# A change to a kernel

A Trainium2 kernel in Tile. Each change is traced through the code before it is run; then its result is given, and at the end why.

## The inputs

From the reference program:

~~~python
D_MODEL = 1024
BATCH = 1
SEQ = 512
DEPTH = 1
SB_HEADS = 8
SB_HEAD_DIM = 64
SB_WIDTH = SB_HEADS * SB_HEAD_DIM
Q_BLOCK = 128
CONV_WIDTH = D_MODEL // 2
CONV_K = 3
MEM_LEN = 256
MEM_HEADS = 4
MEM_HEAD_DIM = D_MODEL // MEM_HEADS
FFN_HIDDEN = -(-8 * D_MODEL // (3 * 256)) * 256
EPS = 1e-6
IN_SPLITS = (SB_WIDTH, SB_WIDTH, SB_WIDTH, CONV_WIDTH, CONV_WIDTH, CONV_WIDTH, D_MODEL, D_MODEL)
IN_WIDTH = sum(IN_SPLITS)
kernel_name = "hybrid_stickbreak_shortconv_memxattn_swiglu"
_drawn_inputs = setup_inputs
def setup_inputs(seed: int = 0) -> dict:
    key = jax.random.key(seed)
    ks = jax.random.split(key, 20)
    f32 = jnp.float32
    def w(k, shape, fan_in):
        return jax.random.normal(k, shape, f32) * (fan_in ** -0.5)
    def gain(k, shape):
        return 1.0 + 0.05 * jax.random.normal(k, shape, f32)
    return {
        "x": jax.random.normal(ks[0], (BATCH, SEQ, D_MODEL), f32),
        "mem": jax.random.normal(ks[1], (BATCH, MEM_LEN, D_MODEL), f32),
        "norm_mix": gain(ks[2], (DEPTH, D_MODEL)),
        "w_in": w(ks[3], (DEPTH, D_MODEL, IN_WIDTH), D_MODEL),
        "conv_w": w(ks[4], (DEPTH, CONV_K, CONV_WIDTH), CONV_K),
        "w_branch_a": w(ks[5], (DEPTH, SB_WIDTH, D_MODEL), SB_WIDTH),
        "w_branch_b": w(ks[6], (DEPTH, CONV_WIDTH, D_MODEL), CONV_WIDTH),
        "w_mix_out": w(ks[7], (DEPTH, D_MODEL, D_MODEL), D_MODEL),
        "norm_mem_q": gain(ks[8], (DEPTH, D_MODEL)),
        "norm_mem_kv": gain(ks[9], (DEPTH, D_MODEL)),
        "w_mem_q": w(ks[10], (DEPTH, D_MODEL, D_MODEL), D_MODEL),
        "w_mem_kv": w(ks[11], (DEPTH, D_MODEL, 2 * D_MODEL), D_MODEL),
        "w_mem_o": w(ks[12], (DEPTH, D_MODEL, D_MODEL), D_MODEL),
        "norm_ffn": gain(ks[13], (DEPTH, D_MODEL)),
        "w_ffn_in": w(ks[14], (DEPTH, D_MODEL, 2 * FFN_HIDDEN), D_MODEL),
        "w_ffn_out": w(ks[15], (DEPTH, FFN_HIDDEN, D_MODEL), FFN_HIDDEN),
        "norm_final": gain(ks[16], (D_MODEL,)),
    }
def setup_inputs(seed=0):
    import zlib
    import numpy as np
    out = dict(_drawn_inputs(seed))
    spreads = {}
    factors = {'norm_mem_q': 8.0, 'norm_mem_kv': 8.0, 'norm_ffn': 8.0}
    for name, (base, spread) in spreads.items():
        noise = np.random.default_rng([zlib.crc32(name.encode()), seed]).standard_normal(out[name].shape)
        drawn = base * np.exp(spread * noise) if base else spread * noise
        out[name] = __import__('jax').numpy.asarray(drawn.astype(out[name].dtype))
    for name, factor in factors.items():
        out[name] = (out[name] * factor).astype(out[name].dtype)
    return out
~~~

## The kernel

This version passes the check below. Parts that the changes do not touch are left out, as marked.

~~~python
from contextlib import ExitStack
import concourse.bass as bass
import concourse.tile as tile
from concourse import mybir
from concourse.masks import make_identity
from concourse._compat import with_exitstack
F32 = mybir.dt.float32
F32R = mybir.dt.float32r
AF = mybir.ActivationFunctionType
ALU = mybir.AluOpType
P = 128
D = 1024
S = 512
KD = D // P
TT = S // P
HEADS = 8
HD = 64
SBW = HEADS * HD
MEM = 256
MT = MEM // P
MH = 4
HID = 2816
NF = HID // P
HS = S // 2
NJ = NF // 2
EPS = 1e-6
MEM_AT = (1, 3, 5, 7)
MEAN_AT = 13
EARLY = 2
WARM = 8
FIRST = 4
SUMS_AT = 1
SUMS_FIRST = 8
LIGHT = 3
BEHIND = 7
O_Q, O_K, O_V, O_U, O_GB, O_GC, O_A, O_B = 0, 512, 1024, 1536, 2048, 2560, 3072, 4096
@with_exitstack
def hybrid_layer(ctx: ExitStack, tc: tile.TileContext, xT_d, memT_d, cols_d, wv_d, win_d,
                 wbr_d, wmix_d, wmq_d, wmk_d, wmv_d, wmo_d, wfi_d, wfo_d, gfin_d, out):
    nc = tc.nc
    cpool = ctx.enter_context(tc.tile_pool(name="cpool", bufs=1))
    upool = ctx.enter_context(tc.tile_pool(name="upool", bufs=50))
    wpool = ctx.enter_context(tc.tile_pool(name="wpool", bufs=4))
    tpool = ctx.enter_context(tc.tile_pool(name="tpool", bufs=8))
    spool = ctx.enter_context(tc.tile_pool(name="spool", bufs=4))
    pmm = ctx.enter_context(tc.tile_pool(name="pmm", bufs=2, space=bass.MemoryType.PSUM))
    pz = ctx.enter_context(tc.tile_pool(name="pz", bufs=4, space=bass.MemoryType.PSUM))
    po = ctx.enter_context(tc.tile_pool(name="po", bufs=2, space=bass.MemoryType.PSUM))
    dpool = ctx.enter_context(tc.tile_pool(name="dpool", bufs=1, space=bass.MemoryType.DRAM))
    stick = ExitStack()
    lpool = stick.enter_context(tc.tile_pool(name="lpool", bufs=4))
    count = [0, 0]
    chain = []
    def nm(s):
        count[0] += 1
        return f"{s}{count[0]}"
    def unit(s, cols=512):
        return upool.tile([P, cols], F32R, tag="u", name=nm(s), padded_shape=[P, 512])
    def tmp(s, cols=512):
        return tpool.tile([P, cols], F32, tag="t", name=nm(s), padded_shape=[P, 512])
    def f(ap):
        return ap.bitcast(F32)
    def mmtile(s, pool=None, tag="mm"):
        return (pool or pmm).tile([P, 512], F32, tag=tag, name=nm(s))
    def ztile(s):
        return mmtile(s, pz, "z")
    def otile(s):
        return mmtile(s, po, "o")
    ident = cpool.tile([P, P], F32, tag="ident", name="ident")
    make_identity(nc, ident)
    neg_f = cpool.tile([P, P], F32, tag="neg_f", name="neg_f")
    nc.vector.memset(neg_f, -1.0)
    neg1 = cpool.tile([P, P], F32R, tag="neg1", name="neg1")
    nc.vector.tensor_copy(neg1, neg_f)
    tri_f = cpool.tile([P, P], F32, tag="tri_f", name="tri_f")
    nc.gpsimd.affine_select(out=tri_f, in_=neg_f, compare_op=ALU.is_ge, fill=0.0, base=0,
                            pattern=[[-1, P]], channel_multiplier=1)
    negtri = cpool.tile([P, P], F32R, tag="negtri", name="negtri")
    nc.vector.tensor_copy(negtri, tri_f)
    eps_t = cpool.tile([P, 1], F32, tag="eps_t", name="eps_t")
    nc.vector.memset(eps_t, EPS)
    nc.vector.memset(neg_f, 1.0 / D)
    mean_r = cpool.tile([P, P], F32R, tag="mean_r", name="mean_r")
    nc.vector.tensor_copy(mean_r, neg_f)
    exps, casts, lead, lows, loads = [], [], [], [], []
    def after(i, earlier):
        for e in earlier:
            tc.add_manual_dep(i.ins, e.ins.name, mybir.DependencyInfo(
                mybir.DependencyClass.NoSync, mybir.DependencyReason.DATA), reason="order")
    def log_exp_tables(last):
        i = nc.scalar.preload_act_table_set("natural_log_exp_and_others")
        after(i, [last])
        return [i]
    def rstd_of(var, n, s, tables=()):
        def new(t):
            return tmp(t, n) if n > TT else spool.tile([P, n], F32, tag=t, name=nm(t))
        v, y, a = new("rv"), new("ry"), new("ra")
        r = cpool.tile([P, n], F32, tag=s, name=nm(s))
        after(nc.scalar.activation(y, var, AF.Ln, bias=eps_t), tables)
        nc.vector.tensor_scalar(out=v, in0=var, scalar1=EPS, scalar2=None, op0=ALU.add)
        exps.append(nc.scalar.activation(y, y, AF.Exp, scale=-0.5))
        nc.vector.tensor_tensor(out=a, in0=y, in1=y, op=ALU.mult)
        nc.vector.scalar_tensor_tensor(out=a, in0=a, scalar=-0.5, in1=v, op0=ALU.mult,
                                       op1=ALU.mult)
        nc.vector.scalar_tensor_tensor(out=r, in0=a, scalar=1.5, in1=y, op0=ALU.add, op1=ALU.mult)
        return r
    def chained(i):
        after(i, chain[-1:])
        chain.append(i)
    def load_w(src, cols=P):
        k = D // cols
        raw = wpool.tile([P, D], F32, tag="wr", name=nm("wr"))
        i = nc.sync.dma_start(raw, src)
        loads.append(i)
        if count[1] < FIRST:
            count[1] += 1
            chained(i)
        hi = wpool.tile([P, k, cols], F32R, tag="wh", name=nm("wh"))
        lo = wpool.tile([P, k, cols], F32R, tag="wl", name=nm("wl"))
        h2, l2 = (t.rearrange("p k c -> p (k c)") for t in (hi, lo))
        after(nc.scalar.copy(h2, raw), lead[-1:])
        lows.append(nc.vector.tensor_tensor(out=l2, in0=raw, in1=f(h2), op=ALU.subtract))
        return hi, lo
    def mm3(ps, a, b, start, stop, **kw):
        nc.tensor.matmul(ps, a[0], b[0], start=start, stop=False, **kw)
        nc.tensor.matmul(ps, a[0], b[1], start=False, stop=False, **kw)
        nc.tensor.matmul(ps, a[1], b[0], start=False, stop=stop, **kw)
    def gemm(ps, w, act, k0=0):
        n = len(act)
        for k in range(n):
            mm3(ps, (w[0][:, k0 + k, :], w[1][:, k0 + k, :]), act[k], k == 0, k == n - 1)
    def split(src, s, scale=None, cols=512):
        hi, lo = unit(s + "h", cols), unit(s + "l", cols)
        if scale is None:
            casts.append(nc.scalar.copy(hi, src))
            nc.vector.tensor_tensor(out=lo, in0=src, in1=f(hi), op=ALU.subtract)
        else:
            nc.scalar.activation(hi, src, AF.Copy, scale=scale)
            nc.vector.scalar_tensor_tensor(out=lo, in0=src, scalar=scale, in1=f(hi),
                                           op0=ALU.mult, op1=ALU.subtract)
        return hi, lo
    def squares_mean(acc, n):
        parts = unit("acch", n * P), unit("accl", n * P)
        nc.vector.tensor_copy(parts[0], acc)
        nc.vector.tensor_tensor(out=parts[1], in0=acc, in1=f(parts[0]), op=ALU.subtract)
        def mean(bank):
            vp = bank("varb")[:, :n * P]
            for i in range(2):
                nc.tensor.matmul(vp, mean_r, parts[i], start=i == 0, stop=i == 1)
            return vp
        def along(s, tables=(), bank=otile):
            vp = mean(bank)
            return rstd_of(vp, n * P, s, tables)
        def turned(s, tables=(), bank=otile):
            row = tmp("vrow")
            nc.scalar.copy(row[0:1, :n * P], mean(bank)[0:1, :])
            return rstd_of(turned_row(row[0:1, :n * P], n, "v" + s, nc.sync, nc.sync), n, s, tables)
        return along, turned
    def turned_row(row, n, s, store, load):
        d = dpool.tile([1, n * P], F32, tag="row" + s, name=nm("row"))
        store.dma_start(d, row)
        t = cpool.tile([P, n], F32, tag=s, name=nm(s))
        load.dma_start(t, d.rearrange("o (t p) -> p (o t)", p=P))
        return t
    xg, wv = [], []
    acc0 = tmp("acc")
    x_raw = [f(unit("xk")) for _ in range(KD)]
    w_raw = [f(unit("wk")) for _ in range(KD)]
    gcol = cpool.tile([P, 4 * KD + 3 * TT], F32, tag="gcol", name="gcol")
    first = nc.scalar.dma_start(gcol, cols_d)
    table = nc.scalar.preload_act_table_set("natural_log_exp_and_others")
    after(table, [first])
    for k in range(KD):
        xk, wk = x_raw[k], w_raw[k]
# ... lines 175 to 179 left out
    for _ in range(WARM):
        nc.tensor.matmul(warm, neg1, neg1[:, None, :].broadcast_to([P, S // P, P]), start=True,
                         stop=True)
    with tc.manual_schedule(engines={mybir.EngineType.Activation, mybir.EngineType.DVE}):
        for k in range(KD):
            xk, wk = x_raw[k], w_raw[k]
            if k > 0:
                xg.append(split(xk, "xg", g_mix[:, k:k + 1]))
            if k == 0:
                hi, lo = unit("wvh"), unit("wvl")
                nc.vector.tensor_copy(hi, wk)
                nc.vector.tensor_tensor(out=lo, in0=wk, in1=f(hi), op=ALU.subtract)
                wv.append((hi, lo))
                xg.append(split(xk, "xg", g_mix[:, k:k + 1]))
            else:
                wv.append(split(wk, "wv"))
            square = nc.scalar.activation(acc0 if k == 0 else xk, xk, AF.Square)
            if k > 0:
                nc.vector.tensor_tensor(out=acc0, in0=acc0, in1=xk, op=ALU.add)
        lead.append(square)
    mean0 = squares_mean(acc0, TT)
    def stacked(src, odd):
        u = unit("v").rearrange("p (a s d) -> p a s d", s=2, d=HD)
        hi, lo = u[:, :, odd, :], u[:, :, 1 - odd, :]
        src = src.rearrange("p (a b d) -> p a b d", b=2, d=HD)[:, :, odd, :]
        nc.scalar.copy(hi, src)
        nc.vector.tensor_tensor(out=lo, in0=src, in1=f(hi), op=ALU.subtract)
        return u
    vps = [ztile("v") for _ in range(TT)]
    for k in range(KD):
        terms = ((0, 0), (0, 1), (1, 0))
        for some in ((term,) for term in terms) if k == 0 else (terms,):
            for t in range(TT):
                sl = slice(t * P, (t + 1) * P)
                for a, b in some:
                    nc.tensor.matmul(vps[t], xg[k][a][:, sl], wv[k][b],
                                     start=k == 0 and (a, b) == (0, 0),
                                     stop=k == KD - 1 and a == 1)
    v = [[stacked(vps[t], h) for h in range(2)] for t in range(TT)]
    r0b = mean0[0]("r0b")
    r0 = turned_row(r0b[0:1, :], TT, "r0", nc.gpsimd, nc.gpsimd)
    def project(col):
        w = load_w(win_d[col // P])
        ps = mmtile("pr")
        gemm(ps, w, xg)
        return ps
    qs, ks = {}, {}
    HALVES = slice(0, HD), slice(HD, P)
    def qk_part(p, i):
        ps = project((O_Q, O_K)[i] + p * P)
        t = tmp("qk")
        nc.vector.scalar_tensor_tensor(out=t, in0=ps, scalar=(HD ** -0.5, 1.0)[i], in1=r0b,
                                       op0=ALU.mult, op1=ALU.mult)
        if i:
            ks[p] = [unit("k") for _ in range(2)]
            for h, hs in enumerate(HALVES):
                casts.append(nc.scalar.copy(ks[p][h][hs, :], t[hs, :]))
            for h, hs in enumerate(HALVES):
                nc.vector.tensor_tensor(out=ks[p][h][HALVES[1 - h], :], in0=t[hs, :],
                                        in1=f(ks[p][h][hs, :]), op=ALU.subtract)
            return
        qs[p] = [[unit("q") for _ in range(2)] for _ in range(2)]
        for h, hs in enumerate(HALVES):
            casts.append(nc.scalar.copy(qs[p][h][0][hs, :], t[hs, :]))
        for h, hs in enumerate(HALVES):
            hi, lo = qs[p][h]
            nc.vector.tensor_tensor(out=lo[hs, :], in0=t[hs, :], in1=f(hi[hs, :]),
                                    op=ALU.subtract)
        for part in range(2):
            for h, hs in enumerate(HALVES):
                q = f(qs[p][h][part])
                nc.sync.dma_start(q[HALVES[1 - h], :], q[hs, :])
    gates = {}
    def gate(m, j):
        ps = project((O_A, O_B)[j] + m * P)
        t = gates[m, j] = tmp("g")
        nc.vector.tensor_tensor(out=t, in0=ps, in1=r0b, op=ALU.mult)
    yb, held_t = [], [None]
    def conv(c, i):
        if i == 0:
            ps = project(O_GC + c * P)
            gc = held_t[0] = tmp("gc")
            nc.vector.tensor_tensor(out=gc, in0=ps, in1=r0b, op=ALU.mult)
        elif i == 1:
            ps = project(O_U + c * P)
            gc = held_t[0]
            cu = cpool.tile([P, S + 2], F32, tag="cu", name=nm("cu"), bufs=2)
            nc.gpsimd.memset(cu[:, 0:2], 0.0)
            nc.vector.tensor_tensor(out=cu[:, 2:], in0=ps, in1=r0b, op=ALU.mult)
            nc.vector.tensor_tensor(out=cu[:, 2:], in0=cu[:, 2:], in1=gc, op=ALU.mult)
            t = held_t[0] = tmp("cv")
            nc.vector.tensor_scalar(out=t, in0=cu[:, 2:],
                                    scalar1=cw[:, 2 * TT + c:2 * TT + c + 1],
                                    scalar2=None, op0=ALU.mult)
            for j in (1, 0):
                nc.vector.scalar_tensor_tensor(out=t, in0=cu[:, j:j + S],
                                               scalar=cw[:, j * TT + c:j * TT + c + 1],
                                               in1=t, op0=ALU.mult, op1=ALU.add)
        else:
            ps = project(O_GB + c * P)
            gb = tmp("gb")
            nc.vector.tensor_tensor(out=gb, in0=ps, in1=r0b, op=ALU.mult)
            nc.vector.tensor_tensor(out=gb, in0=gb, in1=held_t[0], op=ALU.mult)
            yb.append(split(gb, "y"))
    oT = []
    steps = [(p, kt) for p in range(TT) for kt in range(TT - 1, -1, -1)]
    zs, sp, av, ops = {}, {}, {}, {}
    def span(kt):
        return kt * P, S - kt * P
    def causal(t):
        t = t[:, :, :P]
        nc.gpsimd.affine_select(out=t, in_=t, compare_op=ALU.is_gt, fill=0.0, base=0,
                                pattern=[[0, t.shape[1]], [1, P]], channel_multiplier=-1)
    def heads_of(kt):
        return ((0, 1),) if kt >= TT - 2 else ((0,), (1,))
    def by_head(t, n):
        return t.rearrange("p (h c) -> p h c", c=n)
    rest, later = {}, {}
    def lsplit(t, n, tag, bufs):
        hi, lo = (lpool.tile([P, n], F32R, tag=tag, name=nm(tag), bufs=bufs) for _ in range(2))
        nc.scalar.copy(hi, t)
        nc.vector.tensor_tensor(out=lo, in0=t, in1=f(hi), op=ALU.subtract)
        return hi, lo
    def part_of(parts, hs, some, n):
        i = hs.index(some[0])
        return [t[:, i * n:(i + len(some)) * n] for t in parts]
    def scores(p, kt):
        c0, n = span(kt)
        keys = slice(kt * P, (kt + 1) * P)
        zs[p, kt] = []
        for hs in heads_of(kt):
            bank = ztile("z")
            zs[p, kt].append(bank)
            for i, h in enumerate(hs):
                for part in range(2):
                    nc.tensor.matmul(bank[:, i * n:(i + 1) * n], ks[p][h][:, keys],
                                     qs[p][h][part][:, c0:], start=i + part == 0, stop=part == 1,
                                     skip_group_check=True)
        for hs, bank in zip(heads_of(kt), zs[p, kt]):
            w = len(hs) * n
            z = bank[:, :w]
            e = tmp("e")[:, :w]
            nc.scalar.activation(e, z, AF.Abs)
            nc.scalar.activation(e, e, AF.Exp, scale=-1.0)
            nc.scalar.activation(e, e, AF.Ln, bias=1.0)
            nc.vector.scalar_tensor_tensor(out=e, in0=z, scalar=0.0, in1=e, op0=ALU.max,
                                           op1=ALU.add)
            causal(by_head(e, n))
            bufs = 4 // len(hs)
            sp[p, kt, hs] = lsplit(e, w, f"l{kt}", bufs)
            if kt == TT - 1:
                later[hs] = e
                rest[p, kt - 1, hs] = sp[p, kt, hs]
            elif kt > 0:
                t = by_head(e, n)[:, :, P:]
                before = heads_of(kt + 1)[0] if len(heads_of(kt + 1)) == 1 else hs
                old = by_head(part_of([later[before]], before, hs, n - P)[0], n - P)
                nc.vector.tensor_tensor(out=t, in0=t, in1=old, op=ALU.add)
                later[hs] = e
                rest[p, kt - 1, hs] = lsplit(e, w, f"r{kt}", bufs)
    def carried(p, kt, hs):
        n = span(kt + 1)[1]
        before = hs if (p, kt, hs) in rest else (0, 1)
        return [by_head(t, n) for t in part_of(rest[p, kt, before], before, hs, n)]
    def weights(p, kt):
        c0, n = span(kt)
        av[p, kt] = {}
        for hs, bank in zip(heads_of(kt), zs[p, kt]):
            w = len(hs) * n
            z = bank[:, :w]
            if kt < TT - 1:
                for part in carried(p, kt, hs):
                    nc.tensor.matmul(by_head(z, n)[:, :, P:], neg1, part, start=False, stop=False,
                                     skip_group_check=True)
            for part in sp[p, kt, hs]:
                nc.tensor.matmul(z, negtri, part, start=False, stop=True, skip_group_check=True)
            a = tmp("a")[:, :w]
            exps.append(nc.scalar.activation(a, z, AF.Exp))
            causal(by_head(a, n))
            ah, al = unit("ah")[:, :w], unit("al")[:, :w]
            r = r0[:, kt:kt + 1]
            nc.vector.tensor_scalar(out=ah, in0=a, scalar1=r, scalar2=None, op0=ALU.mult)
            nc.vector.scalar_tensor_tensor(out=al, in0=a, scalar=r, in1=f(ah), op0=ALU.mult,
                                           op1=ALU.subtract)
            for h in hs:
                av[p, kt][h] = part_of((ah, al), hs, (h,), n)
    def values(p, kt):
        c0 = span(kt)[0]
        if kt == TT - 1:
            ops[p] = [otile("o") for _ in range(2)]
        for h in range(2):
            w = v[kt][h][:, p, :, :]
            for i in range(2):
                nc.tensor.matmul(ops[p][h][:, c0:], w, av[p, kt][h][i],
                                 start=kt == TT - 1 and i == 0, stop=kt == 0 and i == 1,
                                 skip_group_check=True)
        if kt == 0:
            t = tmp("ot")
            for h in range(2):
                hs, other = (slice(j * HD, (j + 1) * HD) for j in (h, 1 - h))
                nc.scalar.copy(t[hs, :], ops[p][h][other, :])
                nc.vector.tensor_tensor(out=t[hs, :], in0=ops[p][h][hs, :], in1=t[hs, :],
                                        op=ALU.add)
            oT.append(split(t, "o"))
    accm = tmp("accm", MEM)
    def load_mem(k2, t):
        nc.sync.dma_start(t, memT_d[2 * k2 * P:(2 * k2 + 2) * P, :].rearrange("(j p) t -> p j t",
                                                                              p=P))
    def mem_square(k2):
        mk = f(unit("mk")).rearrange("p (j t) -> p j t", j=2)
        load_mem(k2, mk)
        nc.scalar.activation(mk, mk, AF.Square)
        for j in range(2):
            if k2 + j == 0:
                nc.gpsimd.tensor_copy(accm, mk[:, j, :])
            else:
                nc.gpsimd.tensor_tensor(out=accm, in0=accm, in1=mk[:, j, :], op=ALU.add)
    fill = []
    for p in range(TT):
        if p + 1 < TT:
            fill += [(qk_part, p + 1, 0), (qk_part, p + 1, 1)]
        fill += [(conv, p, i) for i in range(3)]
    for m in range(EARLY):
        fill += [(gate, m, 0), (gate, m, 1)]
    n_fill = len(fill)
    qk_part(0, 0)
    qk_part(0, 1)
    scores(*steps[0])
    for i in range(len(steps) + 1):
        if i in MEM_AT:
            mem_square(MEM_AT.index(i))
        if i == MEAN_AT - 4:
            mean = squares_mean(accm, MT)
        if i == MEAN_AT:
            rmb = mean[0]("rmb")
            rm = turned_row(rmb[0:1, :], MT, "rm", nc.gpsimd, nc.gpsimd)
        while fill and (n_fill - len(fill) < (i + 1) * (n_fill - 1) / len(steps)
                        if i < len(steps) else True):
            g, *args = fill.pop(0)
            g(*args)
        if i + 1 < len(steps):
            scores(*steps[i + 1])
        if i < len(steps):
            weights(*steps[i])
        if i > 0:
            values(*steps[i - 1])
    stick.close()
    xpool = ctx.enter_context(tc.tile_pool(name="xpool", bufs=8))
    sums = []
    def weight_sums(some, behind):
        for n, j in enumerate(some):
            t = prepool.tile([P, 4, 512], F32, tag="pre", name=nm("pre"))
            if n < 2:
                nc.gpsimd.tensor_copy(t[:, 0, 0:1], f(behind)[:, 0:1])
            nc.gpsimd.dma_start(t, wfo_d[j])
            for a, b in ((0, 2), (2, 1), (1, 0), (3, 1)):
                nc.gpsimd.tensor_tensor(out=t[:, a, :], in0=t[:, a, :], in1=t[:, b, :], op=ALU.add)
            d = dpool.tile([P, 4, 512], F32, tag=f"sums{j}", name=nm("sums"))
            nc.gpsimd.dma_start(d, t)
            sums.append(d)
    prestack = ExitStack()
    prepool = prestack.enter_context(tc.tile_pool(name="prepool", bufs=2))
    mg = []
    def mem_split(k2):
        mk = xpool.tile([P, 2, MEM], F32, tag="x", name=nm("mk"))
        load_mem(k2, mk)
        his, los = unit("mgh"), unit("mgl")
        for j in range(2):
            k = 2 * k2 + j
            hi, lo = (u[:, j * MEM:(j + 1) * MEM] for u in (his, los))
            nc.scalar.activation(hi, mk[:, j, :], AF.Copy, scale=g_kv[:, k:k + 1])
            nc.vector.scalar_tensor_tensor(out=lo, in0=mk[:, j, :], scalar=g_kv[:, k:k + 1],
                                           in1=f(hi), op0=ALU.mult, op1=ALU.subtract)
            mg.append((hi, lo))
    merged = []
    for m in range(KD):
        sig = []
        for j in range(2):
            if (m, j) not in gates:
                gate(m, j)
            t = gates.pop((m, j))
            sigmoid = nc.scalar.activation(t, t, AF.Sigmoid)
            after(sigmoid, exps[-2:])
            sig.append(t)
        w = load_w(wbr_d[m])
        for j in (1, 0):
            if m == 0 and j == 0:
                gate(EARLY, 0)
            ps = mmtile("br")
            gemm(ps, w, (oT, yb)[j], 4 * j)
            nc.vector.tensor_tensor(out=sig[j], in0=ps, in1=sig[j], op=ALU.mult)
        nc.vector.tensor_tensor(out=sig[0], in0=sig[0], in1=sig[1], op=ALU.add)
        merged.append(split(sig[0], "m"))
        if m == SUMS_AT:
            weight_sums(range(SUMS_FIRST), merged[m][0])
# ... lines 475 to 477 left out
    for m in range(KD):
# ... lines 479 to 488 left out
        km.append((hi, lo))
    vm = [[None] * 2 for _ in range(MT)]
    for n in range(2):
        pss = [ztile("vm") for _ in range(MT)]
# ... lines 493 to 500 left out
        for t in range(MT):
            vm[t][n] = split(pss[t], "vm", rm[:, t:t + 1])
    def forms_of(xe, xo):
        b11, b12, b21, b22 = xe[:, :HS], xe[:, HS:], xo[:, :HS], xo[:, HS:]
# ... lines 505 to 514 left out
        nc.vector.tensor_tensor(out=u[:, HS:], in0=b11, in1=f(u[:, :HS]), op=ALU.subtract)
        (oh, ol), (ch, cl), (dh, dl) = split(xo, "xo"), split(c, "xc"), split(d, "xd")
        a, b = slice(0, HS), slice(HS, S)
        return [(u[:, a], u[:, b]), (oh[:, a], ol[:, a]), (ch[:, a], cl[:, a]),
                (dh[:, a], dl[:, a]), (ch[:, b], cl[:, b]), (dh[:, b], dl[:, b]),
                (oh[:, b], ol[:, b])]
    def residual(w_dram, act, old, gain, pairs=False):
        xs, xn = [], []
        acc = tmp("acc")
        for m in range(KD):
# ... lines 525 to 527 left out
            if old is None:
                xm = xpool.tile([P, S], F32, tag="x", name=nm("x"))
                nc.sync.dma_start(xm, xT_d[m * P:(m + 1) * P, :])
            else:
                xm = old[m]
            nc.vector.tensor_tensor(out=xm, in0=ps, in1=xm, op=ALU.add)
            xs.append(xm)
            if pairs:
                raw = f(unit("xr"))
                nc.scalar.activation(raw, xm, AF.Copy, scale=gain[:, m:m + 1])
                if m % 2:
                    xn.append(forms_of(even, raw))
                else:
                    even = raw
            else:
                xn.append(split(xm, "xg", gain[:, m:m + 1]))
            if m == 0:
                nc.scalar.activation(acc, xm, AF.Square)
            else:
                sq = tmp("sq")
                nc.scalar.activation(sq, xm, AF.Square)
                nc.vector.tensor_tensor(out=acc, in0=acc, in1=sq, op=ALU.add)
        return xs, xn, squares_mean(acc, TT)
    x1, x1g, mean1 = residual(wmix_d, merged, None, g_q)
    weight_sums(range(SUMS_FIRST, NJ), x1g[0][0])
    prestack.close()
    fpool = ctx.enter_context(tc.tile_pool(name="fpool", bufs=2))
    om = []
    def mem_q(h, between=None):
        got = []
        for j in range(2):
            if j and between:
                between()
            w = load_w(wmq_d[2 * h + j])
            ps = mmtile("mq")
            gemm(ps, w, x1g)
            got.append(split(ps, "mq"))
        return got
    r1s = []
    q_next = mem_q(0, lambda: r1s.append(mean1[1]("r1", log_exp_tables(sigmoid))))
    r1 = r1s[0]
    r1s = cpool.tile([P, TT], F32, tag="r1s", name="r1s")
    nc.vector.tensor_scalar(out=r1s, in0=r1, scalar1=(D // MH) ** -0.5, scalar2=None, op0=ALU.mult)
    for h in range(MH):
        q = q_next
# ... lines 573 to 583 left out
        for t2 in range(2):
            ps = scs[t2]
            mx = spool.tile([P, 2], F32, tag="mx", name=nm("mx"))
            nc.vector.reduce_max(mx, ps.rearrange("p (i m) -> p i m", i=2),
                                 axis=mybir.AxisListType.X)
            nb = spool.tile([P, 2], F32, tag="nb", name=nm("nb"))
# ... lines 590 to 593 left out
            su = spool.tile([P, 2], F32, tag="su", name=nm("su"))
            for i in range(2):
                t = 2 * t2 + i
                nc.scalar.activation(pr[:, i * MEM:(i + 1) * MEM], ps[:, i * MEM:(i + 1) * MEM],
                                     AF.Exp, scale=r1s[:, t:t + 1], bias=nb[:, i:i + 1],
                                     accum_out=su[:, i:i + 1])
            rs = spool.tile([P, 2], F32, tag="rsu", name=nm("rsu"))
            nc.vector.reciprocal(rs, su)
            for i in range(2):
                nc.vector.tensor_scalar(out=pr[:, i * MEM:(i + 1) * MEM],
                                        in0=pr[:, i * MEM:(i + 1) * MEM],
                                        scalar1=rs[:, i:i + 1], scalar2=None, op0=ALU.mult)
            prs.append(pr)
        if h + 1 < MH:
            q_next = mem_q(h + 1)
        pt = [otile("pt") for _ in range(MT)]
        for t in range(TT):
            for m in range(MT):
                c = (t % 2) * MEM + m * P
                nc.tensor.transpose(pt[m][:, t * P:(t + 1) * P], prs[t // 2][:, c:c + P], ident)
        ptr = [split(pt[m], "pt") for m in range(MT)]
        for j in range(2):
            ps = ztile("om")
            c = h * 256 + j * P
            sl = slice(c % 512, c % 512 + P)
            for m in range(MT):
                w = vm[m][c // 512]
                mm3(ps, (w[0][:, sl], w[1][:, sl]), ptr[m], m == 0, m == MT - 1)
            om.append(split(ps, "om"))
    x2T, x2f, mean2 = residual(wmo_d, om, x1, g_ffn, True)
    KP = KD // 2
    AHEAD = 6
    SUM_AHEAD = 2
    FORM_TAGS = "wh", "wl"
    raws = {}
    def ffn_load(m):
        a = wfi_d[m].rearrange("p (i c) -> p i c", i=4)
        s13, wg = ((fpool, "wg") if (m % 3, t) in ((1, "ws"), (2, "wg")) else (wpool, "wr")
                   for t in ("ws", "wg"))
        s13 = s13[0].tile([P, 2, 512], F32, tag=s13[1], name=nm("ws"))
        i = nc.sync.dma_start(s13, a[:, 2:3, :].broadcast_to([P, 2, 512]))
        if m < 2:
            after(i, [loads[-6]])
        wg = wg[0].tile([P, 2, 512], F32, tag=wg[1], name=nm("wg"))
        i = nc.sync.dma_start(wg, a[:, 0:2, :])
        if m < 2:
            after(i, [loads[-6]])
        a22 = fpool.tile([P, 512], F32, tag="w2", name=nm("a22"), bufs=4)
        i = nc.sync.dma_start(a22, a[:, 3, :])
        if m < 2:
            after(i, [loads[-6]])
        nc.gpsimd.dma_start(s13, a[:, 0:4:3, :], accum_op=ALU.add)
        raws[m] = [wg[:, 0, :], wg[:, 1, :], s13[:, 1, :], None, s13[:, 0, :], a22, None]
    def ffn_raw(m, i, eng=nc.vector):
        if m not in raws:
            ffn_load(m)
        w = raws[m]
        if w[i] is None:
            w[i] = fpool.tile([P, 512], F32, tag="w2", name=nm("s2"), bufs=4)
            a, b = (w[2], w[0]) if i == 3 else (w[3], w[1])
            eng.tensor_tensor(out=w[i], in0=a, in1=b, op=ALU.add)
        return w[i]
    wforms, made = {}, [0]
    def ffn_form(m, i):
        raw = ffn_raw(m, i)
        w = wpool.tile([P, 2, 512], F32R, tag=FORM_TAGS[made[0] % 2], name=nm("wf"))
        made[0] += 1
        nc.scalar.copy(w[:, 0, :], raw)
        nc.vector.tensor_tensor(out=w[:, 1, :], in0=raw, in1=f(w[:, 0, :]), op=ALU.subtract)
        wforms[m, i] = w
    def product(ps, m, i, ks=range(KP)):
        w = wforms[m, i]
        for k in ks:
            hi, lo = (w[:, j, k * P:(k + 1) * P] for j in range(2))
            xh, xl = x2f[k][i]
            for j, (a, b) in enumerate(((hi, xh), (hi, xl), (lo, xh))):
                nc.tensor.matmul(ps[:, :HS], a, b, start=i < 3 and k == 0 and j == 0,
                                 stop=k == KP - 1 and j == 2, skip_group_check=True)
    banks, silus = {}, []
    acts = {}
    def bank_of(m, i):
        if i == 0:
            banks[m] = {"z": ztile("z"), "s": tmp("sa"), "t": tmp("sb")}
        elif i == 1:
            banks[m]["v"] = mmtile("v")
            banks[m]["g"] = tmp("fg")
        elif i == 2:
            banks[m]["y"] = otile("y")
        return banks[m]["zvyzzzy"[i]]
    def reads(m, i):
        b = banks[m]
        z, s, t = b["z"][:, :HS], b["s"], b["t"]
        if i in (0, 3, 4):
            nc.scalar.copy((s[:, :HS], None, None, s[:, HS:], t[:, :HS])[i], z)
        elif i == 1:
            nc.vector.tensor_tensor(out=b["g"][:, :HS], in0=b["v"][:, :HS], in1=s[:, :HS],
                                    op=ALU.add)
        elif i == 6:
            nc.vector.tensor_tensor(out=b["g"][:, HS:], in0=b["y"][:, :HS], in1=s[:, HS:],
                                    op=ALU.add)
    def second(m):
        b = banks[m]
        nc.vector.tensor_tensor(out=b["t"][:, HS:], in0=b["y"][:, :HS], in1=b["t"][:, :HS],
                                op=ALU.add)
    def evict(m, part):
        b = banks[m]
# ... lines 700 to 702 left out
        elif part == 1:
            silus.append(nc.scalar.activation(g, g, AF.Silu))
        else:
            j, odd = divmod(m, 2)
            if not odd:
                acts[j] = f(unit("a1")), f(unit("a2"))
            to = slice(odd * HS, (odd + 1) * HS)
            for half, u in enumerate((b["z"][:, :HS], b["t"][:, HS:])):
                sl = slice(half * HS, (half + 1) * HS)
                nc.vector.scalar_tensor_tensor(out=acts[j][half][:, to], in0=u, scalar=-1.0,
                                               in1=g[:, sl], op0=ALU.mult, op1=ALU.mult)
            if not odd:
# ... lines 715 to 717 left out
    for m in range(NF):
        if m < NF - 2:
            uses += [(m, 3), (m + 1, 0), (m, 4), (m + 1, 1), (m, 5), (m + 1, 2), (m, 6)]
        elif m == NF - 2:
            uses += [(m, 3), (m + 1, 0), (m, 4), (m + 1, 1), (m + 1, 2), (m + 1, 3), (m, 5),
                     (m + 1, 4), (m, 6), (m + 1, 5), (m + 1, 6)]
    r2b = [None]
    rt = []
    nrt = cpool.tile([P, TT], F32, tag="nrt", name="nrt")
    def turn_r2():
        rt.append(turned_row(r2b[0][0:1, :], TT, "rt", nc.gpsimd, nc.gpsimd))
        nc.gpsimd.tensor_scalar(out=nrt, in0=rt[0], scalar1=-1.0, scalar2=None, op0=ALU.mult)
    forms, ows = {}, {}
    def halves(t):
        return t[:, :HS], t[:, HS:]
    def cast_of(src, s, cols=512):
        hi, lo = unit(s + "h", cols), unit(s + "l", cols)
        nc.scalar.copy(hi, src)
        return src, hi, lo
    def rest_of(src, hi, lo):
        nc.vector.tensor_tensor(out=lo, in0=src, in1=f(hi), op=ALU.subtract)
    def cast_half(src, s):
        hi, lo = halves(unit(s))
        nc.scalar.copy(hi, src)
        return src, hi, lo
    def pair_of(i, j, parts):
        forms[i, j] = parts[1:]
    def both_of(i0, i1, j, parts):
        for i, hi, lo in zip((i0, i1), halves(parts[1]), halves(parts[2])):
            forms[i, j] = hi, lo
    def cast_first(j):
        parts = cast_of(acts[j][0], "f01")
        both_of(0, 1, j, parts)
        return parts
    def n2_of(out_, j):
        n1, b22 = halves(acts[j][1])
        nc.vector.scalar_tensor_tensor(out=out_, in0=n1, scalar=-1.0, in1=b22, op0=ALU.mult,
                                       op1=ALU.subtract)
    def t34_of(j, n2):
        b = acts[j][0].rearrange("p (i t) -> p i t", i=2)
        nc.vector.scalar_tensor_tensor(out=b, in0=n2[:, None, :].broadcast_to([P, 2, HS]),
                                       scalar=-1.0, in1=b, op0=ALU.mult, op1=ALU.subtract)
    def half_form(i, j, n):
        parts = cast_half(halves(acts[j][1])[n], "fh")
        pair_of(i, j, parts)
        return parts
    def act_first(j):
        rest_of(*cast_first(j))
# ... lines 766 to 780 left out
    def act_third(j):
        parts = cast_of(acts[j][0], "f45")
        both_of(4, 5, j, parts)
        rest_of(*parts)
        if j < LIGHT:
            rest_of(*half_form(6, j, 1))
    def out_cast(j, src, i0, i1):
        raw = wpool.tile([P, 2, 512], F32, tag="wr", name=nm("wr"))
        nc.sync.dma_start(raw, src)
        hi = wpool.tile([P, 2, 512], F32R, tag="wh", name=nm("wh"))
        lo = wpool.tile([P, 2, 512], F32R, tag="wl", name=nm("wl"))
        nc.scalar.copy(hi, raw)
        for n, i in enumerate((i0, i1)):
            ows[i, j] = hi[:, n, :], lo[:, n, :]
        return raw, hi, lo
    def out_pair(*args):
        rest_of(*out_cast(*args))
    def out_one(j):
        if j % 2 == 0:
            n = min(2, NJ - j)
            raw = ows["q3"] = wpool.tile([P, 2, 512], F32, tag="wr", name=nm("wr"))
            nc.sync.dma_start(raw[:, :n, :], wfo_d[j:j + n, :, 0:512].rearrange("j p c -> p j c"))
        raw = ows["q3"][:, j % 2, :]
        w = wpool.tile([P, 2, 512], F32R, tag=FORM_TAGS[j % 2], name=nm("wq"))
        nc.scalar.copy(w[:, 0, :], raw)
        rest_of(raw, w[:, 0, :], w[:, 1, :])
        ows[5, j] = w[:, 0, :], w[:, 1, :]
    def wq(j):
        return wfo_d[j].rearrange("p (s c) -> p s c", s=4)[:, 1:4:2, :]
    def w01(j):
        return j, wq(j), 0, 1
    def w23(j):
        return j, sums[j][:, 0:2, :], 2, 3
    def w46(j):
        return j, sums[j][:, 2:4, :], 4, 6
    first_parts = []
    for j in range(2, NJ - 2):
        first_parts.append(lambda j=j: (out_pair(*w01(j)), act_first(j)))
        first_parts.append(lambda j=j: (out_pair(*w23(j)), act_second(j)))
    for j in (NJ - 2, NJ - 1):
        first_parts.append(lambda j=j: (out_pair(*w01(j)), act_first(j)))
    for j in (NJ - 2, NJ - 1):
        first_parts.append(lambda j=j: (out_pair(*w23(j)), act_second(j)))
    for n in range(AHEAD + SUM_AHEAD):
        ffn_raw(*uses[n], nc.gpsimd)
    for n in range(AHEAD):
        ffn_form(*uses[n])
    with tc.manual_schedule(engines={mybir.EngineType.PE, mybir.EngineType.Activation,
# ... lines 829 to 834 left out
        for n, (m, i) in enumerate(uses):
# ... lines 836 to 839 left out
            if i == 4:
                reads(m, i)
            else:
                if i == 1 and m > 0:
                    second(m - 1)
                reads(m, i)
            if n + AHEAD < len(uses):
                ffn_form(*uses[n + AHEAD])
            if n + AHEAD + SUM_AHEAD < len(uses):
                ffn_raw(*uses[n + AHEAD + SUM_AHEAD])
            if (m, i) == (0, 6):
                r2b[0] = mean2[0]("r0b", bank=mmtile)
                turn_r2()
            if i == 0 and m > 1:
                evict(m - 2, 0)
            elif i == 4 and 0 < m < NF - 1:
                evict(m - 1, 1)
            elif i == 1 and m > 1:
                evict(m - 2, 2)
            if (m, i) == (NF - 2, 6):
# ... lines 860 to 864 left out
            if (m, i) == (NF - 1, 5):
# ... lines 866 to 869 left out
                x3 = half_form(3, 1, 0)
            if n == len(uses) - 6:
                w, x = out_cast(*w01(0)), cast_first(0)
                rest_of(*w)
# ... lines 874 to 889 left out
        def run(i, j, subs=range(2)):
            for s2 in subs:
                ts = slice(s2 * P, (s2 + 1) * P)
                (ah, al), (wh, wl) = forms[i, j], ows[i, j]
                for n, (a, b) in enumerate(((ah, wh), (ah, wl), (al, wh))):
                    nc.tensor.matmul(res[i][s2], a[:, ts], b, start=j == 0 and n == 0,
                                     stop=j == NJ - 1 and n == 2)
        def part():
            if first_parts:
                first_parts.pop(0)()
        def plus(s, a, b):
            t = f(unit(s))
            nc.vector.tensor_tensor(out=t, in0=a, in1=b, op=ALU.add)
            return t
        for j in (0, 1):
# ... lines 905 to 913 left out
        for j in range(2, NJ - 2):
# ... lines 915 to 920 left out
            if NJ - 2 - LIGHT <= j + 1 < NJ - 2 + 1:
                n = j + 1 - (NJ - 2 - LIGHT)
                if n < LIGHT:
                    t34_of(n, halves(acts[n][1])[0])
        last = NJ - 2, NJ - 1
        for j in last:
            run(0, j)
        part()
        s0 = []
        for j in last:
            run(1, j)
        for s2 in range(2):
            s0.append(tmp("s0"))
            nc.scalar.copy(s0[s2], res[0][s2])
        act_third(0)
        for j in last:
            run(3, j)
        l1 = [plus("l1", res[1][s2], s0[s2]) for s2 in range(2)]
        out_pair(*w46(0))
        act_third(1)
        for j in last:
            run(2, j)
        u = [plus("u", res[3][s2], s0[s2]) for s2 in range(2)]
# ... lines 944 to 948 left out
        for h in range(2):
            nc.sync.dma_start(gain[h], gfin_d[:, h * 512:(h + 1) * 512].broadcast_to([P, 512]))
            nc.scalar.activation(gain[h], gain[h], AF.Copy, scale=-0.5)
        ss = cpool.tile([P, 2 * TT], F32, tag="ss", name="ss")
        def onto(out_, p, t, old, sign=1):
            nc.vector.scalar_tensor_tensor(out=out_, in0=p,
                                           scalar=(rt[0] if sign > 0 else nrt)[:, t:t + 1], in1=old,
                                           op0=ALU.mult, op1=ALU.add)
        ys = {}
        def square(t, h):
            nc.scalar.activation(tmp("sq"), ys[t, h], AF.Square, scale=D ** -0.5,
                                 accum_out=ss[:, h * TT + t:h * TT + t + 1])
        def gained(t, h):
            y = ys[t, h]
            nc.gpsimd.tensor_tensor(out=y, in0=y, in1=gain[h], op=ALU.mult)
        def turned(t, h):
            x = otile("xt")
            for c in range(4):
                nc.tensor.transpose(x[:, c * P:(c + 1) * P],
                                    x2T[4 * h + c][:, t * P:(t + 1) * P], ident)
            return x
# ... lines 970 to 986 left out
        def settle():
            if pending:
                begin(*pending.pop(0))
# ... lines 990 to 1016 left out
        rms = cpool.tile([P, 4 * TT], F32, tag="rms", name="rms")
        var, rv, ry, ra = (rms[:, i * TT:(i + 1) * TT] for i in range(4))
        def rstd(ts):
            nc.vector.tensor_tensor(out=var[:, ts], in0=ss[:, :TT][:, ts], in1=ss[:, TT:][:, ts],
                                    op=ALU.add)
            after(nc.scalar.activation(ry[:, ts], var[:, ts], AF.Ln, bias=eps_t), tables)
            nc.vector.tensor_scalar(out=rv[:, ts], in0=var[:, ts], scalar1=EPS, scalar2=None,
                                    op0=ALU.add)
            nc.scalar.activation(ry[:, ts], ry[:, ts], AF.Exp, scale=-0.5)
        def rstd_end(ts):
            a, y = ra[:, ts], ry[:, ts]
            if ts.stop - ts.start == 1:
                nc.vector.tensor_scalar(out=a, in0=y, scalar1=y, scalar2=rv[:, ts], op0=ALU.mult,
                                        op1=ALU.mult)
            else:
                nc.vector.tensor_tensor(out=a, in0=y, in1=y, op=ALU.mult)
                nc.vector.tensor_tensor(out=a, in0=a, in1=rv[:, ts], op=ALU.mult)
            nc.vector.scalar_tensor_tensor(out=a, in0=a, scalar=-3.0, in1=y, op0=ALU.add,
                                           op1=ALU.mult)
        def store(t, h, how):
            y, r = ys[t, h], ra[:, t:t + 1]
            if how == "act":
                nc.scalar.activation(y, y, AF.Copy, scale=r)
            elif how == "dve":
                nc.vector.tensor_scalar(out=y, in0=y, scalar1=r, scalar2=None, op0=ALU.mult)
            else:
                nc.vector.scalar_tensor_tensor(out=y, in0=y, scalar=r, in1=gain[h], op0=ALU.mult,
                                               op1=ALU.mult)
            q = nc.scalar if (t, h) == (1, 0) else nc.sync
            q.dma_start(out[t * P:(t + 1) * P, h * 512:(h + 1) * 512], y)
        def end(s2):
            for j in range(BEHIND, NJ):
                run(5, j, [s2])
            onto(ys[s2, 1], res[5][s2], s2, ys[s2, 1], -1)
# ... lines 1051 to 1069 left out
_OUT = ((512, 1024), 'float32')
def _layout(x, mem, norm_mix, w_in, conv_w, w_branch_a, w_branch_b, w_mix_out, norm_mem_q,
            norm_mem_kv, w_mem_q, w_mem_kv, w_mem_o, norm_ffn, w_ffn_in, w_ffn_out, norm_final):
    import numpy as np
    def by_column(w, cols=P, k=KD):
        n = w.shape[1] // cols
        return w.reshape(k, P, n, cols).transpose(2, 1, 0, 3).reshape(n, P, k * cols)
    def by_row(w):
        return w.reshape(4, 2, P, 512).transpose(0, 2, 1, 3).reshape(4, P, 1024)
    def by_pair(w):
        return w.reshape(KD // 2, 2, P, 2, NF, P).transpose(4, 2, 3, 1, 0, 5).reshape(NF, P, 2048)
# ... lines 1081 to 1083 left out
    slots = (q[:, 1, :, 1], q[:, 0, :, 0], q[:, 0, :, 1], q[:, 1, :, 0])
# ... lines 1085 to 1103 left out
def kernel(**inputs):
# ... lines 1105 to 1109 left out
    args = [nc.dram_tensor(n, a.shape, mybir.dt.from_np(a.dtype), kind="ExternalInput").ap()
            for n, a in arrays.items()]
    out = nc.dram_tensor("out_0_dram", _OUT[0], mybir.dt.from_np(np.dtype(_OUT[1])),
# ... lines 1113 to 1118 left out
~~~

## The check

Each version is built for the chip and then run in the instruction-level simulator with its race detector on. The run must end, and the outputs must be finite and agree with the reference within bounds. A version can fail by a data race, a semaphore race, a deadlock, NaN or inf, wrong values, a read of memory that it has not written, or a refusal by the build. The simulator fills memory that was never written with NaN and refuses most reads of bytes that still belong to an earlier tile. Tile gives a tile its slot at its first write; tiles of one tag take their slots in the order in which the code first writes them, while other ready work may be reordered; a deadlock over slots is found when the kernel is built.

## Change 1, to the kernel above

~~~diff
--- before.py
+++ after.py
@@ -129,10 +129,11 @@
         n = len(act)
         for k in range(n):
             mm3(ps, (w[0][:, k0 + k, :], w[1][:, k0 + k, :]), act[k], k == 0, k == n - 1)
-    def split(src, s, scale=None, cols=512):
+    def split(src, s, scale=None, cols=512, last=()):
         hi, lo = unit(s + "h", cols), unit(s + "l", cols)
         if scale is None:
             casts.append(nc.scalar.copy(hi, src))
+            after(casts[-1], last)
             nc.vector.tensor_tensor(out=lo, in0=src, in1=f(hi), op=ALU.subtract)
         else:
             nc.scalar.activation(hi, src, AF.Copy, scale=scale)
@@ -230,10 +231,19 @@
         t = tmp("qk")
         nc.vector.scalar_tensor_tensor(out=t, in0=ps, scalar=(HD ** -0.5, 1.0)[i], in1=r0b,
                                        op0=ALU.mult, op1=ALU.mult)
+        behind.append(lambda *last: qk_parts(p, i, t, last))
+        if p == 0:
+            settle_behind()
+    behind = []
+    def settle_behind(*last):
+        while behind:
+            behind.pop(0)(*last)
+    def qk_parts(p, i, t, last):
         if i:
             ks[p] = [unit("k") for _ in range(2)]
             for h, hs in enumerate(HALVES):
                 casts.append(nc.scalar.copy(ks[p][h][hs, :], t[hs, :]))
+                after(casts[-1], last)
             for h, hs in enumerate(HALVES):
                 nc.vector.tensor_tensor(out=ks[p][h][HALVES[1 - h], :], in0=t[hs, :],
                                         in1=f(ks[p][h][hs, :]), op=ALU.subtract)
@@ -241,6 +251,7 @@
         qs[p] = [[unit("q") for _ in range(2)] for _ in range(2)]
         for h, hs in enumerate(HALVES):
             casts.append(nc.scalar.copy(qs[p][h][0][hs, :], t[hs, :]))
+            after(casts[-1], last)
         for h, hs in enumerate(HALVES):
             hi, lo = qs[p][h]
             nc.vector.tensor_tensor(out=lo[hs, :], in0=t[hs, :], in1=f(hi[hs, :]),
@@ -280,7 +291,7 @@
             gb = tmp("gb")
             nc.vector.tensor_tensor(out=gb, in0=ps, in1=r0b, op=ALU.mult)
             nc.vector.tensor_tensor(out=gb, in0=gb, in1=held_t[0], op=ALU.mult)
-            yb.append(split(gb, "y"))
+            behind.append(lambda *last: yb.append(split(gb, "y", last=last)))
     oT = []
     steps = [(p, kt) for p in range(TT) for kt in range(TT - 1, -1, -1)]
     zs, sp, av, ops = {}, {}, {}, {}
@@ -288,8 +299,9 @@
         return kt * P, S - kt * P
     def causal(t):
         t = t[:, :, :P]
-        nc.gpsimd.affine_select(out=t, in_=t, compare_op=ALU.is_gt, fill=0.0, base=0,
-                                pattern=[[0, t.shape[1]], [1, P]], channel_multiplier=-1)
+        selects.append(nc.gpsimd.affine_select(out=t, in_=t, compare_op=ALU.is_gt, fill=0.0,
+                                               base=0, pattern=[[0, t.shape[1]], [1, P]],
+                                               channel_multiplier=-1))
     def heads_of(kt):
         return ((0, 1),) if kt >= TT - 2 else ((0,), (1,))
     def by_head(t, n):
@@ -385,15 +397,17 @@
     def load_mem(k2, t):
         nc.sync.dma_start(t, memT_d[2 * k2 * P:(2 * k2 + 2) * P, :].rearrange("(j p) t -> p j t",
                                                                               p=P))
+    adds, selects = [], []
     def mem_square(k2):
         mk = f(unit("mk")).rearrange("p (j t) -> p j t", j=2)
         load_mem(k2, mk)
         nc.scalar.activation(mk, mk, AF.Square)
         for j in range(2):
             if k2 + j == 0:
-                nc.gpsimd.tensor_copy(accm, mk[:, j, :])
+                adds.append(nc.gpsimd.tensor_copy(accm, mk[:, j, :]))
             else:
-                nc.gpsimd.tensor_tensor(out=accm, in0=accm, in1=mk[:, j, :], op=ALU.add)
+                adds.append(nc.gpsimd.tensor_tensor(out=accm, in0=accm, in1=mk[:, j, :],
+                                                    op=ALU.add))
     fill = []
     for p in range(TT):
         if p + 1 < TT:
@@ -404,6 +418,8 @@
     n_fill = len(fill)
     qk_part(0, 0)
     qk_part(0, 1)
+    g, *args = fill.pop(0)
+    g(*args)
     scores(*steps[0])
     for i in range(len(steps) + 1):
         if i in MEM_AT:
@@ -421,6 +437,10 @@
             scores(*steps[i + 1])
         if i < len(steps):
             weights(*steps[i])
+            settle_behind(exps[-1])
+            for add in adds:
+                after(add, selects[-1:])
+            adds.clear()
         if i > 0:
             values(*steps[i - 1])
     stick.close()
~~~

### Trace

1. The diff, hunk by hunk.
- `split` gains `last=()`; the cast gets `after(casts[-1], last)`. Tag `u`, ScalarE.
- `qk_part` keeps `t = tmp("qk")` and its VectorE write. The casts, subtractions and DMAs move to `qk_parts`, queued in `behind`. Tags `t` and `u`.
- The k and q casts get `after(casts[-1], last)`.
- `conv` part 2 queues its `split(gb, "y")`, so `gb` (tag `t`) and `yb` are touched later.
- `causal` records its GpSimd select in `selects`.
- `mem_square` records its GpSimd copy and adds in `adds`. These touch `accm` (tag `t`) and `mk` (tag `u`).
- One `fill` entry runs before `scores(*steps[0])`.
- After `weights(*steps[i])`: `settle_behind(exps[-1])`, then `after(add, selects[-1:])` for each add, then `adds.clear()`.

2. Names. `behind`, `adds` and `selects` are bound before `qk_part(0, 0)` and `scores(*steps[0])` are called. `weight_sums(some, behind)` has its own parameter. The later tuple `last = NJ - 2, NJ - 1` does not reach the lambdas, whose `*last` is a parameter. `p, i, t` and `gb` are locals of each call, so no lambda sees a later value. For p == 0, `settle_behind()` runs at once with an empty `last`. Names are sound.

3. Are `qs[p]` and `ks[p]` made before `scores` reads them? `fill` has 5+5+5+3+4 = 22 entries. One is popped early, then the loop pops until the count reaches (i+1)·21/16. Counts are 2 at i=0, 3, 4, 6, 7, 8, 10, 11 at i=7, 12 at i=8, 14, 15, 16, 18 at i=12, 19, 20, 21 at i=15, and 22 at i=16.
- p=1: entries 1 and 2 are settled at the end of i=0; `scores` for step 4 comes at i=3.
- p=2: entries 6 and 7 are settled at i=3 and i=4; first read at i=7.
- p=3: entries 11 and 12 are settled at i=7 and i=8; first read at i=11.
- The last conv entry, the 18th, is settled at i=12, and `yb` is read in the merge loop. Only a gate remains for i=16, where nothing settles.
Every read has its producer earlier in the code, and the `yb` order stays c = 0..3.

4. Could `after(casts[-1], last)` make a loop? `exps[-1]` is the exp of `weights(*steps[i])`, traced before the cast. At i=0 that exp reads pair 0's scores, not pair 1's parts. These edges point backwards in the code. Both ends are on ScalarE, whose queue is strict FIFO, so a NoSync edge there adds order and no data hazard. One question remains: does `t` of `qk` or `gb`, now held longer, starve `a` out of the 8 slots of tag `t`? At i=0 two `qk` tiles are held, pair 1's. The `e` of step 0 and of step 1 and the `a` of step 0 join them: 5 tiles, with 8 slots. At i=3 entries 5 and 6 hold `gb` and one `qk`; `accm`, the step's `a` and at most two to four `e` tiles share the rest, and each `e` is freed by ops that do not need the held casts, except the `later` one. No forced circle shows in this place.

5. Tag `u`, 50 slots. At i=7: `xg` 16, `v` 8, two pairs of q/k 12, `yb` 4, `oT` 2, `mk` 1, `ah`/`al` of step 6 4, and of step 7 4: 51. The overflow is met by the release of step 6's `ah`/`al`, which depends on `values` matmuls that need no new unit; `mk` also frees after its adds. The select that holds the adds is itself ahead of the second `ah`. That does not lock.

6. Now the edges on the adds, which point forwards. `mem_square(0)` runs at the head of i=1 (`MEM_AT` = 1, 3, 5, 7). It traces, with k2 + j == 0, `nc.gpsimd.tensor_copy(accm, mk[:, j, :])`. After `weights(*steps[1])` the loop runs `after(add, selects[-1:])`, so that copy must follow the select of `weights(0, 2)`. Does that select depend on the copy?
- By data: it reads and writes `a`, which comes from exp over a bank; `accm` is not in it.
- By slots: `accm = tmp("accm", MEM)` is a tile of pool `tpool`, tag `t`. Nothing writes it before this copy, so the copy is its first write and takes its slot. Later `a = tmp("a")[:, :w]` in `weights(0, 2)` is of the same tag, first written by `nc.scalar.activation(a, z, AF.Exp)`.

7. Tiles of one tag are first written in the order of the code. In code order for tag `t` at i=1: `accm` (the copy), any tile of the fill (`conv(0, 0)` writes `gc`), the `e` of `scores(0, 1)`, then `a` of `weights(0, 2)`. The circle is then:
- copy into `accm` waits for the select of `weights(0, 2)` (new edge);
- that select waits for exp into `a` (data);
- exp into `a` takes a slot only after `accm` has taken its own (tag order);
- `accm` takes it at the copy.
The number of free slots does not matter: with all 8 free the order alone closes the circle.

8. Is the edge maybe attached to another select? `selects[-1:]` after `weights(0, 2)`: `heads_of(2)` is `((0, 1),)`, one bank, so the last entry is exactly the select on this `a`. The select of `scores(0, 1)` came before it, and its `e` also stands behind `accm` in the tag. Either choice would close the circle. The early call `accm = tmp("accm", MEM)` does not help `accm`, because a `tile()` call gives no slot.

9. The other adds. The second copy of i=1 (j=1), and those of i=3, 5 and 7, add into an `accm` that already has its slot; their `mk` was first written by `load_mem`'s DMA, which carries no new edge. Only the first copy is a first write of a tag-`t` tile. `squares_mean(accm, MT)` at i=9 comes after all of them. The new edges are within GpSimd, and the wait of `accm`'s readers on the adds remains Tile's.

10. Weighing. No new race, stale read or wrong value shows: the moved casts keep their producers and Tile traces their data. The fault of steps 6 to 8 holds on every schedule, since it rests on a manual edge, a data dependence and the tag order. The forecast is that the scheduler finds no instruction able to proceed past `accm`'s slot and the build reports a deadlock.

Verdict before the run: it deadlocks (chance of passing: 9 in 100).

### Result

The version deadlocked.

~~~text
DeadlockException: Deadlock detected!
Tile cu307_1439 (needed by I-1440, InstMemset from kernel.py::278) is waiting for a slot of tag 'cu' of pool 'cpool' (bufs=2); all of that tag's slots are held by cu145_709, cu234_1101.
Tile z148_720 (needed by I-721, InstMatmult from kernel.py::327) is waiting for a slot of tag 'z' of pool 'pz' (bufs=4); all of that tag's slots are held by z103_540, z124_625, z125_628, z147_717.
Tile pr170_814 (needed by I-815, InstMatmult from kernel.py::125) is waiting for a slot of tag 'mm' of pool 'pmm' (bufs=2); all of that tag's slots are held by pr122_598, pr165_780.
Tile wh237_1111 (needed by I-1113, InstTensorCopy from kernel.py::121) is waiting for a slot of tag 'wh' of pool 'wpool' (bufs=4); all of that tag's slots are held by wh168_810, wh189_900, wh209_986, wh231_1072.
Tile wr303_1408 (needed by I-1409, InstDMACopy from kernel.py::113) is waiting for a slot of tag 'wr' of pool 'wpool' (bufs=4); all of that tag's slots are held by wr236_1109, wr258_1204, wr277_1290, wr298_1375.
If the tiles on a line above must be live at the same time, raise bufs= for their tag or give some of them another tag.
  line 1134, in kernel: with tile.TileContext(nc) as tc:
~~~

## Trying a fix

Steps 6 to 8 found it. z103_540, the `scores(0, 2)` bank, stays held because `weights(0, 2)` cannot finish; pr122_598 waits for its `gc`, also behind `accm`. No line reports tag `t` full. `accm` needs a first write without the new edge.

~~~diff
--- before.py
+++ after.py
@@ -400,4 +400,6 @@
     adds, selects = [], []
     def mem_square(k2):
+        if k2 == 0:
+            nc.gpsimd.memset(accm[:, 0:1], 0.0)
         mk = f(unit("mk")).rearrange("p (j t) -> p j t", j=2)
         load_mem(k2, mk)
~~~

The memset becomes the first write of `accm` and waits for no select, so `gc`, `e` and `a` can follow in tag `t`, while every recorded add keeps its edge. The copy overwrites the zeroed column, so values stay the same. `accm` now holds a slot until the adds finish; at i=3 about seven of eight slots are live. A second circle through the held `gb` and `qk` tiles is the remaining risk, and it looks small. Chance of passing: 88 in 100.

The patched version passed the check.

The pass confirms the circle through the first write of `accm`. The patch cures the fault: the one-column memset gives `accm` its slot, and the copy and the adds keep their edges behind the selects. It gives up no part of the change, at the price of one small GpSimd instruction. The forecast's seven live slots at i=3 stay an estimate. `accm` holds its slot beyond the adds, until `squares_mean(accm, MT)` at i=9 has read it. No other printed edge needs mending; the patched version was not run on a chip.

## Why change 1 failed

The deciding rule is the check's own: tiles of one tag are first written in the order of the code. An order edge may therefore not make the first write of one tile wait for an instruction that needs a later tile of the same tag. More slots would not help, since the order alone closes the circle. Before the change the copy into `accm` had no such edge.

On a chip. The build stops while the instructions are being ordered, so no program exists and nothing reaches a chip.

The trace in hindsight. The forecast was right, by the right cause: steps 6 to 8 decided it. One slip: step 9 says "The second copy of i=1 (j=1)", but k2 + j is 1 there, so it is a `tensor_tensor` add; the conclusion stands. The fill counts of step 3 and the sum 51 of step 5 recount correctly. Step 5's list is not exact: it leaves out the four q units of pair 3, which are settled at the end of i=7, and it counts the six units of pair 1, whose last `scores` is traced at i=6. This does not touch the verdict. Step 4's slot count at i=3 was an estimate, and its exception for the `later` tile is wrong: the next `scores` that reads it uses q and k parts settled earlier and needs no held cast. The first build stopped early and left the doubts of steps 4 and 5 open; the patched version keeps the delayed casts and the edges on the adds, and passes.

To carry over. When a manual order edge makes an earlier instruction wait for a later one, check whether the earlier one is the first write of a pool tile, and whether the later one depends on a tile of the same tag that is first written after it.
